# A change to a kernel

A Trainium2 kernel in Tile. Each change is traced through the code before it is run; then its result is given, and at the end why.

## The inputs

From the reference program:

~~~python
D_MODEL = 1024
BATCH = 1
SEQ = 1024
DEPTH = 2
GRID_W = 64
CTX_LEN = 256
N_MIXERS = 2
N_A = (DEPTH + N_MIXERS - 1) // N_MIXERS
N_B = DEPTH // N_MIXERS
LAST_CTX_READER = (DEPTH - 1) - ((DEPTH - 1) % N_MIXERS)
ALPHA = (2 * DEPTH) ** 0.25
BETA = (8 * DEPTH) ** -0.25
GLA_HEADS = 4
GLA_DK = D_MODEL // 2
GLA_DV = D_MODEL
GLA_DK_HEAD = GLA_DK // GLA_HEADS
GLA_DV_HEAD = GLA_DV // GLA_HEADS
GLA_RANK = 16
GLA_GATE_NORM = 16.0
GLA_CHUNK = GRID_W
GLA_Q_SCALE = GLA_DK_HEAD ** -0.5
GLA_CTX_COLS = GLA_DK + GLA_DV + 2 * GLA_RANK
GLA_IN = GLA_CTX_COLS + GLA_DK + GLA_DV
GM_WIDTH = 3 * D_MODEL
GM_GROUPS = 4
GM_CHUNK = 128
GM_ROWS_PER_CHUNK = GM_CHUNK // GRID_W
FFN_HIDDEN = -(-8 * D_MODEL // (3 * 256)) * 256
kernel_name = 'hybrid_gla_gmlp_prefix_dit'
_drawn_inputs = setup_inputs
def setup_inputs(seed: int = 0) -> dict:
    key = jax.random.key(seed)
    ks = jax.random.split(key, 24)
    D = D_MODEL
    def nrm(k, shape, s):
        return jax.random.normal(k, shape, jnp.float32) * s
    return {
        'x': nrm(ks[0], (BATCH, SEQ, D), 1.0),
        'c': nrm(ks[1], (BATCH, D), 1.0),
        'ctx': nrm(ks[2], (BATCH, CTX_LEN, D), 1.0),
        'c_ctx': nrm(ks[3], (D,), 1.0),
        'mod_w': nrm(ks[4], (DEPTH, D, 6 * D), 0.5 * D ** -0.5),
        'mod_b': nrm(ks[5], (DEPTH, 6 * D), 0.02),
        'ln_g': 1.0 + nrm(ks[6], (DEPTH, 2, D), 0.02),
        'ln_b': nrm(ks[7], (DEPTH, 2, D), 0.02),
        'gla_w_in': nrm(ks[8], (N_A, D, GLA_IN), D ** -0.5),
        'gla_w_decay': nrm(ks[9], (N_A, 2, GLA_RANK, GLA_DK), GLA_RANK ** -0.5),
        'gla_b_decay': 1.0 + nrm(ks[10], (N_A, 2, GLA_DK), 0.1),
        'gla_norm_g': 1.0 + nrm(ks[11], (N_A, GLA_DV_HEAD), 0.02),
        'gla_w_out': nrm(ks[12], (N_A, GLA_DV, D), BETA * GLA_DV ** -0.5),
        'gm_w_in': nrm(ks[13], (N_B, D, 2 * GM_WIDTH), D ** -0.5),
        'gm_ln_g': 1.0 + nrm(ks[14], (N_B, GM_WIDTH), 0.02),
        'gm_ln_b': nrm(ks[15], (N_B, GM_WIDTH), 0.02),
        'gm_w_s': nrm(ks[16], (N_B, GM_GROUPS, GM_CHUNK, GM_CHUNK), GM_CHUNK ** -0.5),
        'gm_b_s': 1.0 + nrm(ks[17], (N_B, GM_CHUNK, GM_GROUPS), 0.02),
        'gm_w_out': nrm(ks[18], (N_B, GM_WIDTH, D), BETA * GM_WIDTH ** -0.5),
        'ffn_w_gate': nrm(ks[19], (DEPTH, D, FFN_HIDDEN), D ** -0.5),
        'ffn_w_up': nrm(ks[20], (DEPTH, D, FFN_HIDDEN), D ** -0.5),
        'ffn_w_down': nrm(ks[21], (DEPTH, FFN_HIDDEN, D), BETA * FFN_HIDDEN ** -0.5),
    }
def setup_inputs(seed=0):
    import zlib
    import numpy as np
    out = dict(_drawn_inputs(seed))
    spreads = {}
    factors = {'ctx': 6.738,
     'c_ctx': 8.0,
     'mod_b': 4.215,
     'gla_w_decay': 4.64,
     'gla_b_decay': 8.0,
     'gla_norm_g': 39.487,
     'gm_ln_g': 47.88,
     'gm_ln_b': 50.073,
     'gm_b_s': 51.106}
    for name, (base, spread) in spreads.items():
        noise = np.random.default_rng([zlib.crc32(name.encode()), seed]).standard_normal(out[name].shape)
        drawn = base * np.exp(spread * noise) if base else spread * noise
        out[name] = __import__('jax').numpy.asarray(drawn.astype(out[name].dtype))
    for name, factor in factors.items():
        out[name] = (out[name] * factor).astype(out[name].dtype)
    return out
~~~

## The kernel

This version passes the check below. Parts that the changes do not touch are left out, as marked.

~~~python
import math
from contextlib import ExitStack
import concourse.bass as bass
import concourse.tile as tile
from concourse import mybir
from concourse._compat import with_exitstack
F32 = mybir.dt.float32
F32R = mybir.dt.float32r
U32 = mybir.dt.uint32
NOSYNC = mybir.DependencyInfo(mybir.DependencyClass.NoSync, mybir.DependencyReason.DATA)
AF = mybir.ActivationFunctionType
ALU = mybir.AluOpType
P = 128
D = 1024
NF = D // P
T = 1024
NT = T // P
LC = 256
NH = 4
# ... lines 20 to 24 left out
HID = 2816
NHID = HID // P
GMW = 3072
NGM = GMW // P
# ... lines 29 to 38 left out
BG = 2
EARLY = 4
BGR = 2
FBG = 2
VDEL = 2
OPEN = 1
LATE = 2
# ... lines 46 to 54 stand in the diff
def backbone(
    ctx: ExitStack,
    tc: tile.TileContext,
    x, c, ctx_in, c_ctx, mod_w, mod_b, ln_g, ln_b,
    gla_w_in, gla_w_decay, gla_b_decay, gla_norm_g, gla_w_out,
    gm_w_in, gm_ln_g, gm_ln_b, gm_w_s, gm_b_s, gm_w_out,
    ffn_w_gate, ffn_w_up, ffn_w_down,
    cst, tri, msk,
    out,
):
    nc = tc.nc
    V = nc.vector
    S = nc.scalar
    G = nc.gpsimd
# ... lines 69 to 71 left out
    rp = ctx.enter_context(tc.tile_pool(name="rp", bufs=6))
# ... lines 73 to 77 left out
    pm = ctx.enter_context(tc.tile_pool(name="pm", bufs=4, space=PSUM))
# ... lines 79 to 81 left out
    def nm(s):
        cnt[0] += 1
        return f"{s}_{cnt[0]}"
    def R(shape=(P, D), dt=F32):
        return rp.tile(list(shape), dt, tag="r", name=nm("raw"))
    def W(shape, dt=F32R):
        return wp.tile(list(shape), dt, tag="w", name=nm("w"))
    def Z(shape=(P, D), dt=F32, name="z"):
        return zp.tile(list(shape), dt, tag="z", name=nm(name))
    def SS(shape=(P, 512), dt=F32, name="s"):
        return sp.tile(list(shape), dt, tag="s", name=nm(name))
    def KK(shape=(P, P), dt=F32, name="k"):
        return kp.tile(list(shape), dt, tag="k", name=nm(name))
    def TT(n=8, name="t"):
        return tpool.tile([P, n], F32, tag="t", name=nm(name))
    def PM(shape=(P, 512)):
        return pm.tile(list(shape), F32, tag="pm", name=nm("pm"))
    def PA(shape=(P, 512)):
        return pa.tile(list(shape), F32, tag="pa", name=nm("pa"))
    def f32(ap):
        return ap.bitcast(F32)
    def sub_lo(lo, src, hi):
        V.tensor_tensor(out=lo, in0=src, in1=f32(hi), op=ALU.subtract)
    def mm3(ps, lhs, rhs, first, last):
        nc.tensor.matmul(ps, lhsT=lhs[0], rhs=rhs[0], start=first, stop=False)
        nc.tensor.matmul(ps, lhsT=lhs[0], rhs=rhs[1], start=False, stop=False)
        nc.tensor.matmul(ps, lhsT=lhs[1], rhs=rhs[0], start=False, stop=last)
    def mmf(ps, lhsT, rhs, first=True, last=True):
        nc.tensor.matmul(ps, lhsT=lhsT, rhs=rhs, start=first, stop=last)
# ... lines 111 to 120 left out
    ident = cst_t[:, 0:P]
# ... lines 122 to 125 left out
    ps = PA()
    nc.tensor.transpose(ps[:, 0:34], vec0[0:34, :], ident[0:34, 0:34])
    S.activation(cols0[:, 0:16].rearrange("p (f w) -> p f w", w=2),
                 ps[:, 0:16].rearrange("p (w f) -> p f w", w=2), AF.Silu)
# ... lines 130 to 132 left out
    def ada_acc(i, n):
        acc = Z(name="ada")
        brow = R()
        nc.sync.dma_start(brow[0:1, :], mod_b[i:i + 1, n * D:(n + 1) * D])
        for kt in range(NF):
            sc = cols0[:, 2 * kt:2 * kt + 1]
            raw = R()
            nc.sync.dma_start(raw, mod_w[i, kt * P:(kt + 1) * P, n * D:(n + 1) * D])
            if kt == 0:
                V.tensor_scalar(acc, raw, sc, None, op0=ALU.mult)
                V.tensor_tensor(out=acc[0:1, :], in0=acc[0:1, :], in1=brow[0:1, :], op=ALU.add)
            else:
                V.scalar_tensor_tensor(acc, raw, sc, acc, op0=ALU.mult, op1=ALU.add)
            if kt < NF - 1:
                yield
        return acc
    box = {}
    pending = []
    def background(steps):
        for _ in range(steps):
            if not pending:
                return
            try:
                next(pending[0])
            except StopIteration:
                pending.pop(0)
    def ada_col(acc, dst):
        ps = PA()
        for f in range(NF):
            mmf(ps[:, f:f + 1], acc[:, f * P:(f + 1) * P], ones[:, 0:1])
        V.tensor_copy(dst, ps[:, 0:NF])
    def ada_row(key, i, n):
        acc = yield from ada_acc(i, n)
        d = dr.tile([1, D], F32, name="row_" + key)
        for hh in range(2):
            sl = slice(hh * 512, (hh + 1) * 512)
            ps = PA()
            mmf(ps, ones, acc[:, sl])
            row = SS(name="grow")
            S.copy(row[0:1, :], ps[0:1, :])
            nc.sync.dma_start(d[:, sl], row[0:1, :])
        box[key] = d[0, :]
        yield
    def col_tile(name):
        return cp.tile([P, NF], F32, name=name)
    def next_cols(key, i, s, li, n_sh, n_sc):
        Sc, Bc = col_tile("S" + key), col_tile("B" + key)
        ada_col((yield from ada_acc(li, n_sh)), Bc)
        yield
        ada_col((yield from ada_acc(li, n_sc)), Sc)
        V.tensor_scalar(Sc, Sc, 1.0, None, op0=ALU.add)
        t = TT(name="lb")
        o = 48 + (i * 2 + s) * 8
        V.tensor_tensor(out=t[:, 0:NF], in0=cols1[:, o:o + 8], in1=Sc, op=ALU.mult)
        V.tensor_tensor(out=Bc, in0=Bc, in1=t[:, 0:NF], op=ALU.add)
        V.scalar_tensor_tensor(Sc, Sc, -0.5, cols1[:, 32 + o:40 + o], op0=ALU.mult, op1=ALU.mult)
        box[key] = (Sc, Bc)
# ... lines 190 to 194 left out
        for kt in range(NF):
# ... lines 196 to 207 left out
        ps = PA((P, NF, 2))
# ... lines 209 to 222 left out
    ps = PA()
# ... lines 224 to 227 left out
    def make_a(src, Sc, Bc, dst, n):
        w = n * P
        for f in range(NF):
# ... lines 231 to 235 left out
            hi, lo = dst(f)
# ... lines 237 to 246 left out
    def a_dst2(tp):
        half, o = tp // 2, (tp % 2) * 256
        return lambda f: tuple(A[half][p][f // 2][:, f % 2, o:o + 256] for p in range(2))
    def load2(src, tp):
        ts = []
# ... lines 252 to 270 left out
    def w_col(w, c0):
        raw = R((P, NF, P))
        nc.sync.dma_start(raw, w[:, c0:c0 + P].rearrange("(k p) c -> p k c", p=P))
        hi, lo = W((P, NF, P)), W((P, NF, P))
# ... lines 275 to 277 left out
    def w_blk(w, c0):
        his, los = [], []
        for g in range(2):
# ... lines 281 to 283 left out
            hi, lo = W((P, 4, 256)), W((P, 4, 256))
# ... lines 285 to 289 left out
    def w_down(w, j, grow, after=None, early=False):
        raw = Z(name="wraw") if early else R()
        load = nc.sync.dma_start(raw, w[j * P:(j + 1) * P, :])
        if early:
            queue_after(load, after)
        G.tensor_tensor(out=raw, in0=raw, in1=grow, op=ALU.mult)
        hi, lo = Z(dt=F32R, name="wd"), Z(dt=F32R, name="wd") if early else W((P, D))
# ... lines 297 to 304 left out
        for kt in range(NF):
            mm3(ps, [w[0][:, kt, :], w[1][:, kt, :]], rhs(kt), kt == 0, kt == NF - 1)
    def proj_tok(ps, wb, lhs):
        for kt in range(NF):
# ... lines 309 to 332 left out
        tc.add_manual_dep(pre.ins, after.ins.name, NOSYNC, reason="table set")
# ... lines 334 to 338 left out
    raw = R((P, NF, 32))
# ... lines 340 to 348 left out
        V.tensor_tensor(out=dst[64:96, :], in0=ps[64:96, :], in1=f32(dst[64:96, :]), op=ALU.subtract)
# ... lines 350 to 353 left out
    for half in range(2):
        ps = PM()
# ... lines 356 to 373 left out
    raw = R()
# ... lines 375 to 381 left out
    KQ = {}
    def qk_proj(c0, scale, key, half, ctile=None):
        tiles = KQ.setdefault(key, [None] * 4)
        for q in range(2):
            tiles[half * 2 + q] = Z((P, NH, 256), name=key)
        for h in range(NH):
# ... lines 388 to 390 left out
            for q in range(2):
                dst = tiles[half * 2 + q][:, h, :]
                src = ps[:, q * 256:(q + 1) * 256]
# ... lines 394 to 403 left out
        for vb in range(NH):
# ... lines 405 to 426 left out
    for _ in qk_proj(0, 1.0, "k", 1, kc):
        background(BG)
    ps = PM((P, LC))
    proj_col(ps, wa_v, ac_rhs)
    stack(ASC, ps, LC)
    for _ in v_proj(1, True):
        background(BG)
    def gates(d, stk, o):
        ps = PM()
# ... lines 436 to 438 left out
        after_set(S.activation(u, u, AF.Exp, scale=-1.0), expln)
        S.activation(u, u, AF.Ln, bias=1.0)
        V.scalar_tensor_tensor(u, ps, 0.0, u, op0=ALU.min, op1=ALU.subtract)
        g = Z((P, 2, 512), F32R, "g")
        S.copy(g[:, 0, :], u)
        G.tensor_tensor(out=g[:, 1, :], in0=u, in1=f32(g[:, 0, :]), op=ALU.subtract)
        return g
    def cums(ps, g, h, tmat):
        nc.tensor.matmul(ps, lhsT=g[:, 0, h * P:(h + 1) * P], rhs=tmat, start=True, stop=False)
        nc.tensor.matmul(ps, lhsT=g[:, 1, h * P:(h + 1) * P], rhs=tmat, start=False, stop=True)
# ... lines 449 to 459 left out
    def back_step(t):
        def put(new):
            Sb[t - 1] = new
        def load():
            vt = Z(name="vt")
            nc.sync.dma_start(vt, v_d[t * P:(t + 1) * P, :])
            return lambda h: vt[:, h * 256:(h + 1) * 256]
        return dict(d=1, stk=AS, o=t * P, old=lambda: Sb[t], put=put, v=load,
                    k=lambda h0, h1: kq("k", t, h0, h1))
    def chain(steps):
        def decay(s):
            s["g"] = gates(s["d"], s["stk"], s["o"])
        def keys(s):
            tmat, s["e0"], s["dl"] = ((TFK, 2, 1), (TBK, 0, 128))[s["d"]]
            E = s["E"] = Z((P, 4, 256), name="E")
# ... lines 475 to 490 left out
        def state(s):
            old, new, E = s["old"](), Z((P, NH, 256), name="S"), s["E"]
# ... lines 493 to 512 left out
    def rstd(ss, n, scale, eps, sqrt=False):
        v = TT(name="var")[:, 0:n]
        V.tensor_scalar(v, ss, scale, eps, op0=ALU.mult, op1=ALU.add)
# ... lines 516 to 528 left out
        V.scalar_tensor_tensor(y, w, 3.0, y, op0=ALU.subtract, op1=ALU.mult)
# ... lines 530 to 540 left out
    def stage1(n):
# ... lines 542 to 547 left out
        E = W((P, 8, P), F32)
# ... lines 549 to 554 left out
        V.tensor_tensor(out=Q[:, 1:4:2, :], in0=E[:, 1:4:2, :], in1=kh.to_broadcast([P, 2, P]), op=ALU.mult)
        V.tensor_tensor(out=Q[:, 4:6, :], in0=E[:, 4:6, :], in1=qh.to_broadcast([P, 2, P]), op=ALU.mult)
        G.tensor_tensor(out=Q[:, 6:7, :], in0=E[:, 6:7, :], in1=kh, op=ALU.mult)
        heads[n] = {"E": E, "Q": Q}
    def stage2(n):
# ... lines 560 to 564 left out
        nc.tensor.transpose(px[:, 2, :], Q[:, 3, :], ident)
        X = hd["X"] = KK(name="X")
        V.tensor_tensor(out=X, in0=px[:, 0, :], in1=diag2, op=ALU.mult)
        V.copy_predicated(X, msk_t, px[:, 1, :])
        kT = hd["kT"] = KK(name="kT")
        S.copy(kT, px[:, 2, :])
    def stage3(n):
        t, h = divmod(n, NH)
        hd, tk = heads.pop(n), tok[t]
        St.setdefault(0, S_ctx[0])
        if h == 0:
            tk["ssq"] = TT(name="ssq")
            if t < NT - 1:
                St[t + 1] = Z((P, NH, 256), name="S")
        if h % 2 == 0:
            tk["po"] = PA((P, 2, 256))
# ... lines 581 to 586 left out
        if t < NT - 1:
            pst = PA((P, 256))
            mmf(pst, hd["kT"], vh)
            V.scalar_tensor_tensor(St[t + 1][:, h, :], St[t][:, h, :], hd["E"][:, 2, P - 1:P], pst,
                                   op0=ALU.mult, op1=ALU.add)
        junk = SS((P, 256), name="junk")
        S.activation(junk, oh, AF.Square, accum_out=tk["ssq"][:, h:h + 1])
# ... lines 594 to 599 left out
    def row_tile(src, scale, after=None):
        row = Z(name="row")
        if scale == 1.0:
            queue_after(nc.sync.dma_start(row, src.partition_broadcast(P)), after)
            return row
        raw = R()
        nc.sync.dma_start(raw, src.partition_broadcast(P))
        queue_after(S.activation(row, raw, AF.Copy, scale=scale), after)
        return row
    def og_weights(fs, early=False):
        return [w_down(gla_w_out[0], f, box["g1t"], None, early) for f in fs]
    def og_lhs(fs, hl):
        for f in fs:
            hl.append([Z((P, T), F32R, "ogT") for _ in range(2)])
        for half in range(2):
            for f, h in zip(fs, hl):
                ps = PM()
                for q in range(4):
                    nc.tensor.transpose(ps[:, q * P:(q + 1) * P], OG[half * 4 + q][:, f * P:(f + 1) * P], ident)
                sl = slice(half * 512, (half + 1) * 512)
                col = norm_col[:, f % 2:f % 2 + 1]
                S.activation(h[0][:, sl], ps, AF.Copy, scale=col)
                V.scalar_tensor_tensor(h[1][:, sl], ps, col, f32(h[0][:, sl]), op0=ALU.mult, op1=ALU.subtract)
                yield
    def og_ops(fs):
        hl = []
        wds = box["wd0"] if fs[0] == 0 else og_weights(fs)
        return (lambda j, t: [hl[j][p][:, t * P:(t + 1) * P] for p in range(2)], wds, fs[0] == 0), og_lhs(fs, hl)
    og = {}
    def forward():
        stage0(0)
        for n in range(NS + 2):
            if n == NS - FR:
                box["g1t"] = row_tile(box["g1"], 1.0)
                box["wd0"] = []
            if n + FB in (NS, NS + FS):
                box["wd0"] += og_weights([len(box["wd0"])], True)
            if n == NS - 1:
                og["first"], og["steps"] = og_ops(OGB[0])
            if n >= NS + 2 - len(OGB[0]):
                next(og["steps"])
# ... lines 641 to 652 left out
            yield
    steps = ([ctx_step(1, 0), ctx_step(1, 1), ctx_step(0, 0), ctx_step(0, 1)]
             + [back_step(t) for t in range(NT - 1, 0, -1)])
    slots = chain(steps)
    fwd = forward()
    done, item = 0, 0
    for work in (qk_proj(CTX_COLS, Q_SCALE, "q", 1), qk_proj(0, 1.0, "k", 0), v_proj(0, False),
                 qk_proj(CTX_COLS, Q_SCALE, "q", 0)):
        for _ in work:
# ... lines 662 to 665 left out
            if item > 20 - LEADF:
                next(fwd)
            while done < (len(steps) + 3) * item // 20:
                next(slots, None)
# ... lines 670 to 672 left out
    for _ in fwd:
        pass
    DT0, DT1, MT = PM, PA, PA
    def down_tok(t, lhs, wds):
        res = []
        for ch in range(2):
# ... lines 679 to 682 left out
            res.append(ps)
        return res
    def add_acc(acc, pss):
        for ch in range(2):
            sl = slice(ch * 512, (ch + 1) * 512)
            V.tensor_tensor(out=acc[:, sl], in0=acc[:, sl], in1=pss[ch], op=ALU.add)
    def stats_tok(acc):
        st = kp.tile([P, 2, 6], F32, tag="st", name=nm("st"))
        for ch in range(2):
            V.bn_stats(out=st[:, ch, :], in_=acc[:, ch * 512:(ch + 1) * 512])
# ... lines 693 to 751 stand in the diff
        yield split(a22)
# ... lines 753 to 858 stand in the diff
            mean, y = stats_tok(a)
            if t in NV:
                V.tensor_scalar(a, a, mean, y, op0=ALU.subtract, op1=ALU.mult)
                return
            my = TT(name="my")[:, 0:1]
            V.scalar_tensor_tensor(my, mean, -1.0, y, op0=ALU.mult, op1=ALU.mult)
# ... lines 865 to 871 stand in the diff
    def finish_out(after):
        grow, brow = row_tile(ln_g[1, 1], -0.5, after), row_tile(ln_b[1, 1], 1.0, after)
        def norm(a, t):
            mean, y = stats_tok(a)
            cuts = 2 if t == NT - 1 else 1
            for n in range(cuts):
                w = D // cuts
                sl = slice(n * w, (n + 1) * w)
                V.scalar_tensor_tensor(a[:, sl], a[:, sl], mean, grow[:, sl], op0=ALU.subtract, op1=ALU.mult)
                V.scalar_tensor_tensor(a[:, sl], a[:, sl], y, brow[:, sl], op0=ALU.mult, op1=ALU.add)
                nc.sync.dma_start(out[0, t * P:(t + 1) * P, sl], a[:, sl])
        return norm, lambda half: iter(())
    def last_block(run, js, finish, units):
        run(js, range(4), True)
        first = finish(0)
        for n, t in enumerate(range(4, NT)):
            next(first, None)
            if n == 0:
                next(units, None)
            run(js, [t], True)
        for _ in first:
# ... lines 893 to 900 stand in the diff
        for _ in units:
            pass
    def residual(i, s, xn_d):
        def start(after):
            grow = row_tile(ln_g[i, s], -0.5 * ALPHA, after)
            for t in range(NT):
                acc[t] = Z(name="acc")
                queue_after(nc.sync.dma_start(acc[t], xn_d[t * P:(t + 1) * P, :]), after)
                V.tensor_tensor(out=acc[t], in0=acc[t], in1=grow, op=ALU.mult)
            brow = row_tile(ln_b[i, s], ALPHA, after)
            return lambda t: G.tensor_tensor(out=acc[t], in0=acc[t], in1=brow, op=ALU.add)
        return start
    def out_product(n, hidden, w_out, gate, fin, after, start, units):
        grow, wds = box.pop("opened", None) or (row_tile(box[gate], 1.0, after), {})
        hT = {}
        def prep(js):
            for j in js:
                if j not in wds:
                    wds[j] = w_down(w_out, j, grow, after=after)
                hT[j] = hidden(j, after, js is blocks[-1])
        def run(js, ts, last=False):
# ... lines 922 to 926 left out
            for t in ts:
                add_acc(acc[t], down_tok(t, lhs, [wds[j] for j in js]))
                if last:
                    norm(acc[t], t)
        sizes = SIZES[gate]
        blocks = [list(range(sum(sizes[:b]), sum(sizes[:b + 1]))) for b in range(len(sizes))]
# ... lines 933 to 941 left out
        last_block(run, blocks[-1], finish, units)
    def loaded(src):
        def hidden(j, after, apart):
            raw = R()
            nc.sync.dma_start(raw, src[j * P:(j + 1) * P, :])
            if apart:
                hs = [Z((P, 2, 512), F32R, "hT") for _ in range(2)]
                for h in range(2):
                    sl = raw[:, h * 512:(h + 1) * 512]
                    queue_after(S.copy(hs[h][:, 0], sl), after)
                    sub_lo(hs[h][:, 1], sl, hs[h][:, 0])
                return None, None, hs
            hi, lo = [Z((P, T), F32R, "hT") for _ in range(2)]
            queue_after(S.copy(hi, raw), after)
            sub_lo(lo, raw, hi)
            return hi, lo
        return hidden
    xn1 = dr.tile([T, D], F32, name="xn1")
    norm, finish = finish_next(0, 0, "SB1", xn1, box["F"])
    def og_run(ops, ts, last=False):
        lhs, wds, first = ops
        for t in ts:
            pss = down_tok(t, lhs, wds)
            if first:
                xt = R()
                nc.sync.dma_start(xt, x[0, t * P:(t + 1) * P, :])
                acc[t] = Z(name="acc")
                for ch in range(2):
                    sl = slice(ch * 512, (ch + 1) * 512)
                    V.scalar_tensor_tensor(acc[t][:, sl], xt[:, sl], ALPHA, pss[ch], op0=ALU.mult, op1=ALU.add)
            else:
                add_acc(acc[t], pss)
            if last:
# ... lines 975 to 996 stand in the diff
    h0_d = dr.tile([HID, T], F32, name="h0_d")
    h1_d = dr.tile([HID, T], F32, name="h1_d")
    xn2 = dr.tile([T, D], F32, name="xn2")
    xn3 = dr.tile([T, D], F32, name="xn3")
    for _ in og["steps"]:
        pass
    op = og["first"]
    for fs in OGB[1:]:
        nxt, steps = og_ops(fs)
        for t in range(NT):
            og_run(op, [t])
            for _ in range(2 * (t + 1) * len(fs) // NT - 2 * t * len(fs) // NT):
                next(steps)
        op = nxt
    pending += later[EARLY:]
    last_block(og_run, op, finish, ffn_units(0, h0_d, FBG))
    background(99)
    gw_in = gm_w_in[0]
    gv_d = dr.tile([T, GMW], F32, name="gv_d")
# ... lines 1016 to 1047 stand in the diff
                    if w_ == 0:
                        S.activation(vt[:, :, 0, :], q3(xs[0][n]), AF.Gelu)
                        V.tensor_tensor(out=vt[:, :, 1, :], in0=q3(r["p1"][n]), in1=q3(xs[1][n]), op=ALU.add)
                        S.activation(vt[:, :, 1, :], vt[:, :, 1, :], AF.Gelu)
                    else:
# ... lines 1053 to 1059 stand in the diff
                        gv_d[t0 * P:(t0 + 2) * P, c0 - GMW:c0 - GMW + 512].rearrange("(q p) c -> p q c", p=P),
                        vt.rearrange("p q a c -> p q (a c)"))
# ... lines 1062 to 1068 stand in the diff
    nc.sync.dma_start(bs_col, gm_b_s[0])
    per_g = NGM // GMG
    gm, vhs = {}, {}
    def v_stats():
        for t in range(NT):
            V.bn_aggr(out=mv[:, t, :], in_=gst[:, t])
        V.tensor_scalar(gr[:, 0, :], rstd(mv[:, :, 1], NT, 1.0, LN_EPS, True), -0.5, None, op0=ALU.mult)
        V.scalar_tensor_tensor(gr[:, 1, :], mv[:, :, 0], -1.0, gr[:, 0, :], op0=ALU.mult, op1=ALU.mult)
    def spatial_load(g):
        raw = gm[g] = KK(name="gw")
        nc.sync.dma_start(raw, gm_w_s[0, g])
    def spatial_turn(g):
        ps = PA((P, P))
        nc.tensor.transpose(ps, gm[g], ident)
        wT, dg = KK(name="wT"), KK(name="dg")
        V.tensor_copy(wT, ps)
        V.tensor_scalar(dg, ident, bs_col[:, g:g + 1], None, op0=ALU.mult)
        gm[g] = [wT, dg]
    def spatial_rows(g):
        wT, dg = gm[g]
        ps = PA((P, 2, P))
        mmf(ps[:, 0, :], ones, wT)
        mmf(ps[:, 1, :], ones, dg)
        rows = [KK(name="rows") for _ in range(2)]
# ... lines 1093 to 1095 left out
    def v_load(ct):
        vh = vhs[ct] = Z((P, NT, P))
        nc.sync.dma_start(vh, gv_d[:, ct * P:(ct + 1) * P].rearrange("(t p) c -> p t c", p=P))
    def v_norm(ct):
        vh = vhs[ct]
        for t in range(NT):
            S.activation(vh[:, t, :], vh[:, t, :], AF.Identity, scale=gr[:, 0, t:t + 1], bias=gr[:, 1, t:t + 1])
    def ready(u, g):
        if g is not None:
            spatial_turn(g)
        v_norm(2 * u)
        yield
        if g is not None:
            spatial_rows(g)
        v_norm(2 * u + 1)
        yield
        if u == GMW // 256 - 1:
            grow = row_tile(box["g3"], 1.0)
            box["opened"] = grow, {j: w_down(gm_w_out[0], j, grow) for j in range(OPEN)}
    def v_mix(ct, gu):
        wT, rs, rb = gm[ct // per_g]
        vh = vhs.pop(ct)
        bias = KK(name="bias")
        V.scalar_tensor_tensor(bias, rs, cols1[:, 24 + ct:25 + ct], rb,
                               op0=ALU.mult, op1=ALU.add)
        for half in range(2):
            pv = PA((P, 4, P))
            for q in range(4):
                mmf(pv[:, q, :], vh[:, half * 4 + q, :], wT)
            s = SS((P, 4, P), name="sv")
            V.scalar_tensor_tensor(s, pv, cols1[:, ct:ct + 1],
                                   bias.unsqueeze(1).to_broadcast([P, 4, P]), op0=ALU.mult, op1=ALU.add)
            sl = slice(half * 512, (half + 1) * 512)
            G.tensor_tensor(out=gu[:, sl], in0=gu[:, sl], in1=s.rearrange("p a c -> p (a c)"), op=ALU.mult)
    def v_next(u):
        if u == GMW // 256:
            return
        g = 2 * u // per_g if u == 0 else (2 * u + 2) // per_g
        g = g if g not in gm and g < GMG else None
        v_load(2 * u)
        v_load(2 * u + 1)
        if g is not None:
            spatial_load(g)
        slow.extend([VDEL, ready(u, g), 2])
# ... lines 1140 to 1160 stand in the diff
        'gm_w_out', 'ffn_w_gate', 'ffn_w_up', 'ffn_w_down']
_OUTS = [((1, T, D), 'float32')]
def _consts():
    import numpy as np
    i = np.arange(P)
    eye = np.eye(P, dtype=np.float32)
    cst = np.concatenate([eye, 1.0 + eye, np.ones((P, P), np.float32)], 1).astype(np.float32)
# ... lines 1168 to 1178 left out
def kernel(**inputs):
# ... lines 1180 to 1182 left out
    from concourse import mybir as _mybir
    from concourse.bass_utils import run_bass_kernel_spmd as _run
# ... lines 1185 to 1188 left out
    for name, a in given.items():
        a = _np.ascontiguousarray(a)
        arrays[f"in_{name}_dram"] = a
        args.append(nc.dram_tensor(f"in_{name}_dram", a.shape, _mybir.dt.from_np(a.dtype), kind="ExternalInput").ap())
    for i, (shape, dtype) in enumerate(_OUTS):
        dt = _mybir.dt.from_np(_np.dtype(dtype))
        args.append(nc.dram_tensor(f"out_{i}_dram", shape, dt, kind="ExternalOutput").ap())
# ... lines 1196 to 1199 left out
~~~

## The check

Each version is built for the chip and then run in the instruction-level simulator with its race detector on. The run must end, and the outputs must be finite and agree with the reference within bounds. A version can fail by a data race, a semaphore race, a deadlock, NaN or inf, wrong values, a read of memory that it has not written, or a refusal by the build. The simulator fills memory that was never written with NaN and refuses most reads of bytes that still belong to an earlier tile. Tile gives a tile its slot at its first write; tiles of one tag take their slots in the order in which the code first writes them, while other ready work may be reordered; a deadlock over slots is found when the kernel is built.

## Change 1, to the kernel above

~~~diff
--- before.py
+++ after.py
@@ -46,9 +46,10 @@
 LATES = (2, 0)
 LEADF = 2
 AHEAD = 17
-LEAD = 2
-GAP = 2
-DELAY = 4
+LEAD = 3
+LEADV = 2
+GAP = 1
+DELAY = 2
 OGB = [[0, 1], [2, 3], [4, 5, 6, 7]]
 SIZES = {"g2": [3] * 5 + [2, 5], "g3": [3] * 5 + [2, 2, 5], "g4": [3] * 5 + [2, 5]}
 @with_exitstack
@@ -693,59 +694,80 @@
         mv = TT(name="mv")
         V.bn_aggr(out=mv[:, 0:2], in_=st)
         return mv[:, 0:1], rstd(mv[:, 1:2], 1, 1.0, LN_EPS, True)
-    TI = {"T2": (0, 0), "T1": (0, 1), "T3": (1, 0), "T4": (1, 1)}
-    TB = [None, None]
-    def make_t(src, Sc, Bc, half):
-        b11 = [Z((P, 4, 256), F32R, "b11") for _ in range(2)]
-        b2 = [[Z((P, 2, 512), F32R, "b2") for _ in range(2)] for _ in range(2)]
-        tt = [[[Z((P, 2, 2, 256), F32R, "tt") for _ in range(2)] for _ in range(2)] for _ in range(2)]
-        TB[half] = (b11, b2, tt)
+    TB, KR = {}, {}
+    def new_op(name):
+        TB[name] = [[Z((P, 2, 512), F32R, "t" + name.lower()) for _ in range(2)] for _ in range(2)]
+    def turned(src, f):
+        ps = MT()
+        for t in range(4):
+            nc.tensor.transpose(ps[:, t * P:(t + 1) * P], src[t][:, f * P:(f + 1) * P], ident)
+        return ps
+    def make_first(src, Sc, Bc):
+        for g, name in enumerate(("B11", "B21")):
+            new_op(name)
+            KR[g] = [Z((P, 2, 512), F32, "kr") for _ in range(2)]
+            for f in range(4):
+                ff = g * 4 + f
+                S.activation(KR[g][f // 2][:, f % 2, :], turned(src, ff), AF.Identity,
+                             scale=Sc[:, ff:ff + 1], bias=Bc[:, ff:ff + 1])
+                if f % 2:
+                    hi, lo = [TB[name][p][f // 2] for p in range(2)]
+                    S.copy(hi, KR[g][f // 2])
+                    V.tensor_tensor(out=lo, in0=KR[g][f // 2], in1=f32(hi), op=ALU.subtract)
+                    yield
+    def make_second(src, Sc, Bc):
+        for name in ("T1", "T2", "T3", "B22", "T4"):
+            TB[name] = [[None] * 2 for _ in range(2)]
         for f in range(4):
             bs = []
             for g in range(2):
                 ff = g * 4 + f
-                ps = MT()
-                for t in range(4):
-                    nc.tensor.transpose(ps[:, t * P:(t + 1) * P], src[t][:, ff * P:(ff + 1) * P], ident)
                 bv = SS(name="bv")
-                S.activation(bv, ps, AF.Identity, scale=Sc[:, ff:ff + 1], bias=Bc[:, ff:ff + 1])
+                S.activation(bv, turned(src, ff), AF.Identity, scale=Sc[:, ff:ff + 1], bias=Bc[:, ff:ff + 1])
                 bs.append(bv)
             k1, k2 = bs
-            ta, tb = SS((P, 2, 256), name="ta"), SS((P, 2, 256), name="tb")
-            V.tensor_tensor(out=ta[:, 1, :], in0=k1[:, 256:512], in1=k1[:, 0:256], op=ALU.subtract)
-            V.tensor_tensor(out=tb[:, 0, :], in0=k2[:, 256:512], in1=k1[:, 256:512], op=ALU.subtract)
-            V.tensor_tensor(out=ta[:, 0, :], in0=k2[:, 256:512], in1=ta[:, 1, :], op=ALU.subtract)
-            V.tensor_tensor(out=tb[:, 1, :], in0=k2[:, 0:256], in1=ta[:, 0, :], op=ALU.subtract)
-            def split(dst, v, e):
-                S.copy(dst[0], v)
-                e.tensor_tensor(out=dst[1], in0=v, in1=f32(dst[0]), op=ALU.subtract)
-            fo = f % 2
-            split([b[:, f, :] for b in b11], k1[:, 0:256], G)
-            split([b2[p][f // 2][:, fo, :] for p in range(2)], k2, G)
-            split([tt[p][0][f // 2][:, :, fo, :] for p in range(2)], ta, V)
-            split([tt[p][1][f // 2][:, :, fo, :] for p in range(2)], tb, V)
+            o1, o2 = [KR[g][f // 2][:, f % 2, :] for g in range(2)]
+            t1, t2, t3 = [SS(name=n) for n in ("ta", "tb", "tc")]
+            sub = ALU.subtract
+            def split(name, v, e):
+                for p in range(2):
+                    if f % 2 == 0:
+                        TB[name][p][f // 2] = Z((P, 2, 512), F32R, "t" + name.lower())
+                hi, lo = [TB[name][p][f // 2][:, f % 2, :] for p in range(2)]
+                S.copy(hi, v)
+                e.tensor_tensor(out=lo, in0=v, in1=f32(hi), op=sub)
+            V.tensor_tensor(out=t1, in0=k1, in1=o1, op=sub)
+            V.tensor_tensor(out=t2, in0=k2, in1=t1, op=sub)
+            split("T2", t2, V)
+            split("T1", t1, V)
+            V.tensor_tensor(out=t3, in0=k2, in1=k1, op=sub)
+            V.tensor_tensor(out=t2, in0=o2, in1=t2, op=sub)
+            split("T3", t3, G)
+            split("B22", k2, G)
+            split("T4", t2, V)
             yield
-    def t_op(i, kt, half, p):
-        b11, b2, tt = TB[half]
-        if i == "B11":
-            return b11[p][:, kt, :]
-        if i in ("B21", "B22"):
-            o = 0 if i == "B21" else 256
-            return b2[p][kt // 2][:, kt % 2, o:o + 256]
-        m, w = TI[i]
-        return tt[p][m][kt // 2][:, w, kt % 2, :]
-    PROD = [("A11", "B11", 0), ("S2", "T2", 1), ("S1", "T1", 2), ("A12", "B21", 0),
-            ("S3", "T3", 1), ("S4", "B22", 2), ("A22", "T4", 1)]
-    def w_ops(blk, split):
-        a11, a12, a21, a22, s3 = blk
+    def t_op(i, kt, p):
+        return TB[i][p][kt // 2][:, kt % 2, :]
+    P1, P2 = ("A11", "B11", 0), ("A12", "B21", 0)
+    P3, P4 = ("S4", "B22", 2), ("A22", "T4", 1)
+    P5, P6, P7 = ("S1", "T1", 2), ("S2", "T2", 1), ("S3", "T3", 1)
+    PROD = [P1, P6, P5, P2, P7, P3, P4]
+    REST = [P6, P5, P7, P3, P4]
+    def w_ops(first, second, s3, split, lead):
+        a11, a12 = first()
         sub, add = ALU.subtract, ALU.add
         yield split(a11)
+        if lead:
+            yield split(a12)
+        a21, a22 = second()
+        s3 = s3()
         G.tensor_tensor(out=s3, in0=a11, in1=a21, op=sub)
         V.tensor_tensor(out=a21, in0=a21, in1=a22, op=add)
         V.tensor_tensor(out=a11, in0=a21, in1=a11, op=sub)
         yield split(a11)
         yield split(a21)
-        yield split(a12)
+        if not lead:
+            yield split(a12)
         G.tensor_tensor(out=a12, in0=a12, in1=a11, op=sub)
         yield split(s3)
         yield split(a12)
@@ -753,106 +775,111 @@
     slow = []
     def hp():
         return tc.high_priority(30)
-    def run_units(units):
-        ops = list(units[0][0]())
+    def step():
+        if slow:
+            slow[0] -= 1
+            if slow[0] < 0:
+                slow[0] = slow[2] - 1
+                if next(slow[1], 1) == 1:
+                    slow.clear()
+    def run_units(units, lead):
+        gens = [u[0](True) for u in units[:lead]] or [units[0][0](False)]
+        rs, xss = [{} for _ in units], [{} for _ in units]
+        def prod(n, p, op):
+            _, product, acc_of, _ = units[n]
+            xs, r = xss[n], rs[n]
+            new = p[2] not in xs
+            if new:
+                xs[p[2]] = acc_of(p[2])
+            product(xs[p[2]], op, p[1], new)
+            step()
+            def piece(k):
+                r[k] = [SS(name=k) for _ in xs[p[2]]]
+                return zip(r[k], xs[p[2]])
+            with hp():
+                if p is P1:
+                    for d, q in piece("p1"):
+                        box["p1"] = S.copy(d, q)
+                elif p is P6 or p is P7:
+                    for (d, q), b in zip(piece("u2" if p is P6 else "u3"), r["p1"]):
+                        V.tensor_tensor(out=d, in0=b, in1=q, op=ALU.add)
+                elif p is P5:
+                    for d, q in piece("e"):
+                        S.copy(d, q)
+        ops = [next(g) for g in gens]
         yield
-        for n, (_, product, accs, hs, use) in enumerate(units):
-            nxt = units[n + 1][0]() if n + 1 < len(units) else None
-            xs = accs()
-            x1, x2, x3 = xs
-            r, new, spare = {}, [], []
-            def piece(k, like):
-                if hs is None or len(hs) == 2:
-                    r[k] = [SS(name=k) for _ in like]
-                else:
-                    if not spare:
-                        t = SS(name=k)
-                        spare.extend([t[:, 256:512], t[:, 0:256]])
-                    r[k] = [spare.pop()]
-                return zip(r[k], like)
-            for m, (_, i, x) in enumerate(PROD):
-                product(xs[x], ops[m], i, m < 3)
-                if slow:
-                    slow[0] -= 1
-                    if slow[0] < 0:
-                        slow[0] = slow[2] - 1
-                        if next(slow[1], 1) == 1:
-                            slow.clear()
-                with hp():
-                    if m == 0:
-                        for d, q in piece("p1", x1):
-                            box["p0"], box["p1"] = box.get("p1"), S.copy(d, cut(q, hs))
-                    elif m == 1 or m == 4:
-                        for (d, q), p in zip(piece("u2" if m == 1 else "u3", x2), r["p1"]):
-                            V.tensor_tensor(out=d, in0=p, in1=cut(q, hs), op=ALU.add)
-                    elif m == 2:
-                        for d, q in piece("e", x3):
-                            S.copy(d, cut(q, hs))
-                if nxt is not None:
-                    new.append(next(nxt))
-            ops = new
-            use(xs, r)
+        if lead:
+            nxt = []
+            for n in range(lead):
+                prod(n, P1, ops[n])
+                nxt.append(next(gens[n]))
+            for n in range(lead):
+                prod(n, P2, nxt[n])
+            ops = []
             yield
-    def cut(t, hs):
-        if hs is None or len(hs) == 2:
-            return t
-        return t[:, hs[0] * 256:hs[0] * 256 + 256]
-    def unit_col(w, c0, hs, use):
-        def operands():
+        gen = gens[0]
+        for n, (_, _, _, use) in enumerate(units):
+            follow = None
+            if n + 1 < len(units):
+                follow = gens[n + 1] if n + 1 < lead else units[n + 1][0](False)
+            new = []
+            for m, p in enumerate(REST if n < lead else PROD):
+                while len(ops) <= m:
+                    ops.append(next(gen))
+                prod(n, p, ops[m])
+                if follow is not None and (n + 1 >= lead or m < 5):
+                    new.append(next(follow))
+            ops, gen = new, follow
+            use(xss[n], rs[n])
+            yield
+    def unit_col(w, c0, use):
+        def operands(lead):
             raws = []
-            for g in range(2):
-                raw = R((P, 4, 256))
-                nc.sync.dma_start(
-                    raw, w[g * 512:(g + 1) * 512, c0:c0 + 256].rearrange("(k p) c -> p k c", p=P))
-                raws.append(raw)
-            s3 = SS((P, 4, P), name="s3")
-            return w_ops((raws[0][:, :, 0:P], raws[1][:, :, 0:P], raws[0][:, :, P:256], raws[1][:, :, P:256], s3),
-                         split)
+            def load():
+                for g in range(2):
+                    raw = R((P, 4, 256))
+                    nc.sync.dma_start(
+                        raw, w[g * 512:(g + 1) * 512, c0:c0 + 256].rearrange("(k p) c -> p k c", p=P))
+                    raws.append(raw)
+                return [raw[:, :, 0:P] for raw in raws]
+            return w_ops(load, lambda: [raw[:, :, P:256] for raw in raws], lambda: SS((P, 4, P), name="s3"),
+                         split, lead)
         def split(src):
             op = W((P, 2, 4, P))
             S.copy(op[:, 0], src)
             sub_lo(op[:, 1], src, op[:, 0])
             return op
         def product(ps, op, i, first):
-            for h in hs:
-                o = ps[0][:, h * 256:(h + 1) * 256]
-                for kt in range(4):
-                    for n, (a, b) in enumerate(((0, 0), (0, 1), (1, 0))):
-                        nc.tensor.matmul(o, lhsT=op[:, a, kt, :], rhs=t_op(i, kt, h, b),
-                                         start=first and h == hs[0] and kt == 0 and n == 0, stop=kt == 3 and n == 2,
-                                         skip_group_check=True)
-        return operands, product, lambda: ([PM()], [PM()], [PA()]), hs, use
-    def halves(t, hs, w):
-        return t.rearrange("p (h w t) -> p h w t", h=len(hs), w=2)[:, :, w, :]
-    def h3(t, hs):
-        return cut(t, hs).rearrange("p (h t) -> p h t", t=256)
-    def r3(t):
-        return t.rearrange("p (h t) -> p h t", t=256)
-    def act_blocks(func, ga, gb, xs, r, hs):
-        S.activation(halves(ga, hs, 0), h3(xs[0][0], hs), func)
-        V.tensor_tensor(out=halves(gb, hs, 0), in0=r3(r["p1"][0]), in1=h3(xs[1][0], hs), op=ALU.add)
-        last = G.tensor_tensor(out=halves(gb, hs, 1), in0=r3(r["u3"][0]), in1=r3(r["e"][0]), op=ALU.add)
-        V.tensor_tensor(out=halves(ga, hs, 1), in0=r3(r["u2"][0]), in1=h3(xs[2][0], hs), op=ALU.add)
-        S.activation(halves(ga, hs, 1), halves(ga, hs, 1), func)
+            for kt in range(4):
+                for n, (a, b) in enumerate(((0, 0), (0, 1), (1, 0))):
+                    nc.tensor.matmul(ps[0], lhsT=op[:, a, kt, :], rhs=t_op(i, kt, b),
+                                     start=first and kt == 0 and n == 0, stop=kt == 3 and n == 2,
+                                     skip_group_check=True)
+        return operands, product, lambda x: [(PM, PM, PA)[x]()], use
+    def half(t, w):
+        return t[:, w * 512:(w + 1) * 512]
+    def act_blocks(func, ga, gb, xs, r):
+        S.activation(half(ga, 0), xs[0][0], func)
+        V.tensor_tensor(out=half(gb, 0), in0=r["p1"][0], in1=xs[1][0], op=ALU.add)
+        last = G.tensor_tensor(out=half(gb, 1), in0=r["u3"][0], in1=r["e"][0], op=ALU.add)
+        V.tensor_tensor(out=half(ga, 1), in0=r["u2"][0], in1=xs[2][0], op=ALU.add)
+        S.activation(half(ga, 1), half(ga, 1), func)
         S.activation(gb, gb, func)
         return last
-    def mul_blocks(ga, gb, xs, r, hs):
+    def mul_blocks(ga, gb, xs, r):
         def mul(e, dst, in1):
             e.tensor_tensor(out=dst, in0=dst, in1=in1, op=ALU.mult)
-        mul(V, halves(ga, hs, 0), h3(xs[0][0], hs))
+        mul(V, half(ga, 0), xs[0][0])
         for k, x, g, w in (("p1", 1, gb, 0), ("u2", 2, ga, 1)):
             t = r[k][0]
-            V.tensor_tensor(out=t, in0=t, in1=cut(xs[x][0], hs), op=ALU.add)
-            mul(V, halves(g, hs, w), r3(t))
+            V.tensor_tensor(out=t, in0=t, in1=xs[x][0], op=ALU.add)
+            mul(V, half(g, w), t)
         t = r["u3"][0]
         G.tensor_tensor(out=t, in0=t, in1=r["e"][0], op=ALU.add)
-        mul(G, halves(gb, hs, 1), r3(t))
-    def store_rows(dst, c0, ga, gb, hs):
-        sl = slice(hs[0] * 512, (hs[-1] + 1) * 512)
-        nc.sync.dma_start(dst[c0:c0 + P, sl], ga)
-        nc.sync.dma_start(dst[c0 + P:c0 + 2 * P, sl], gb)
-    def unit_order(n):
-        return [(0, [0]), (0, [1])] + [(u, [0, 1]) for u in range(1, n)]
+        mul(G, half(gb, 1), t)
+    def store_rows(dst, c0, ga, gb):
+        nc.sync.dma_start(dst[c0:c0 + P, :], ga)
+        nc.sync.dma_start(dst[c0 + P:c0 + 2 * P, :], gb)
     acc = [None] * NT
     def finish_next(i, s, key, xn_d, after):
         def norm(a, t):
@@ -865,7 +892,7 @@
             S.activation(a, a, AF.Identity, scale=y, bias=my)
         def finish(half):
             ts = range(half * 4, half * 4 + 4)
-            yield from make_t([acc[t] for t in ts], *box[key], half)
+            yield from (make_first, make_second)[half]([acc[t] for t in ts], *box[key])
             for t in ts:
                 nc.sync.dma_start(xn_d[t * P:(t + 1) * P, :], acc[t])
         return norm, finish
@@ -893,8 +920,7 @@
             pass
         second = finish(1)
         slow.extend([DELAY, second, GAP])
-        for _ in range(box["lead"]):
-            next(units, None)
+        next(units, None)
         slow.clear()
         for _ in second:
             pass
@@ -975,22 +1001,18 @@
                 norm(acc[t], t)
     def ffn_units(i, h_d, steps):
         tiles = {}
-        def gate(u, hs):
+        def gate(u):
             def use(xs, r):
-                if len(hs) == 1:
-                    tiles[u] = [SS(name="gate"), SS(name="gate")]
-                else:
-                    tiles[u] = [Z(name="gate"), Z(name="gate")]
-                box["last"] = act_blocks(AF.Silu, *tiles[u], xs, r, hs)
-            return unit_col(ffn_w_gate[i], u * 256, hs, use)
-        def up(u, hs):
+                tiles[u] = [Z(name="gate"), Z(name="gate")]
+                box["last"] = act_blocks(AF.Silu, *tiles[u], xs, r)
+            return unit_col(ffn_w_gate[i], u * 256, use)
+        def up(u):
             def use(xs, r):
-                mul_blocks(*tiles[u], xs, r, hs)
-                store_rows(h_d, u * 256, *tiles[u], hs)
+                mul_blocks(*tiles[u], xs, r)
+                store_rows(h_d, u * 256, *tiles[u])
                 background(steps)
-            return unit_col(ffn_w_up[i], u * 256, hs, use)
-        box["lead"] = LEAD
-        return run_units([k(u, hs) for u, hs in unit_order(HID // 256) for k in (gate, up)])
+            return unit_col(ffn_w_up[i], u * 256, use)
+        return run_units([k(u) for u in range(HID // 256) for k in (gate, up)], LEAD)
     def ffn_down(i, h_d, key, ln, xn_d, fin, units):
         out_product(NHID, loaded(h_d), ffn_w_down[i], key, fin, box["last"],
                     residual(*ln, xn_d), units)
@@ -1016,32 +1038,30 @@
     gu_d = dr.tile([GMW, T], F32, name="gu_d")
     NVB = GMW // 512
     gst = cp.tile([P, NT, NVB, 6], F32, name="gst")
-    def unit_tok(w, c0, vb, hs):
+    def unit_tok(w, c0, vb):
         def load(g, o):
             raw = R((P, 4, 256))
             nc.sync.dma_start(raw, w[g * 512:(g + 1) * 512, c0 + o:c0 + o + 256].rearrange("(k p) c -> p k c", p=P))
             return raw
-        def operands():
-            return w_ops((load(0, 0), load(1, 0), load(0, 256), load(1, 256), Z((P, 4, 256), name="s3")), split)
+        def operands(lead):
+            return w_ops(lambda: [load(0, 0), load(1, 0)], lambda: [load(0, 256), load(1, 256)],
+                         lambda: Z((P, 4, 256), name="s3"), split, lead)
         def split(src):
             hi, lo = W((P, 4, 256)), W((P, 4, 256))
             S.copy(hi, src)
             sub_lo(lo, src, hi)
             return hi, lo
         def product(ps, op, i, first):
-            for hi_, h in enumerate(hs):
+            for h in range(2):
                 for q in range(2):
-                    o = ps[hi_][:, q * 256:(q + 1) * 256]
+                    o, t = ps[h][:, q * 256:(q + 1) * 256], h * 2 + q
                     for kt in range(4):
                         for n, (a, b) in enumerate(((0, 0), (0, 1), (1, 0))):
-                            nc.tensor.matmul(o, lhsT=t_op(i, kt, h, b)[:, q * P:(q + 1) * P], rhs=op[a][:, kt, :],
+                            nc.tensor.matmul(o, lhsT=t_op(i, kt, b)[:, t * P:(t + 1) * P], rhs=op[a][:, kt, :],
                                              start=first and q == 0 and kt == 0 and n == 0, stop=kt == 3 and n == 2,
                                              skip_group_check=True)
-        nh = len(hs)
-        def accs():
-            return [PM() for _ in range(nh)], [PM() for _ in range(nh)], [PA() for _ in range(nh)]
         def use(xs, r):
-            for n, h in enumerate(hs):
+            for n in range(2):
                 for w_ in range(2):
                     vt = Z((P, 2, 2, 256), name="gv")
                     q3 = lambda t: t.rearrange("p (s c) -> p s c", s=2)
@@ -1053,7 +1073,7 @@
                         V.tensor_tensor(out=vt[:, :, 0, :], in0=q3(r["u2"][n]), in1=q3(xs[2][n]), op=ALU.add)
                         G.tensor_tensor(out=vt[:, :, 1, :], in0=q3(r["u3"][n]), in1=q3(r["e"][n]), op=ALU.add)
                         S.activation(vt, vt, AF.Gelu)
-                    t0 = h * 4 + w_ * 2
+                    t0 = w_ * 4 + n * 2
                     for q in range(2):
                         V.bn_stats(out=gst[:, t0 + q, vb, :], in_=vt[:, q].rearrange("p a c -> p (a c)"))
                     nc.sync.dma_start(
@@ -1062,7 +1082,7 @@
             if vb == NVB - 1:
                 v_stats()
                 v_next(0)
-        return operands, product, accs, None, use
+        return operands, product, lambda x: [(PM, PM, PA)[x]() for _ in range(2)], use
     mv = cp.tile([P, NT, 2], F32, name="gmv")
     gr = cp.tile([P, 2, NT], F32, name="grs")
     bs_col = cp.tile([P, GMG], F32, name="bs_col")
@@ -1140,21 +1160,18 @@
     def unit_u(u):
         def use(xs, r):
             ga, gb = Z(name="gu"), Z(name="gu")
-            box["last"] = act_blocks(AF.Gelu, ga, gb, xs, r, [0, 1])
+            box["last"] = act_blocks(AF.Gelu, ga, gb, xs, r)
             v_mix(2 * u, ga)
             v_mix(2 * u + 1, gb)
-            store_rows(gu_d, u * 256, ga, gb, [0, 1])
+            store_rows(gu_d, u * 256, ga, gb)
             v_next(u + 1)
-        return unit_col(gw_in, u * 256, [0, 1], use)
+        return unit_col(gw_in, u * 256, use)
     def gm_units():
-        box["lead"] = 1
-        return run_units([unit_tok(gw_in, GMW + vb * 512, vb, hs)
-                          for vb, hs in [(0, [0]), (0, [1])] + [(b, [0, 1]) for b in range(1, NVB)]]
-                         + [unit_u(u) for u in range(GMW // 256)])
+        return run_units([unit_tok(gw_in, GMW + vb * 512, vb) for vb in range(NVB)]
+                         + [unit_u(u) for u in range(GMW // 256)], LEADV)
     ffn_down(0, h0_d, "g2", (0, 0), xn1, lambda after: finish_next(0, 1, "SB2", xn2, after), gm_units())
     out_product(NGM, loaded(gu_d), gm_w_out[0], "g3", lambda after: finish_next(1, 0, "SB3", xn3, after),
                 box["p1"], residual(0, 1, xn2), ffn_units(1, h1_d, 0))
-    box["lead"] = 0
     ffn_down(1, h1_d, "g4", (1, 0), xn3, finish_out, iter(()))
 _INS = ['x', 'c', 'ctx', 'c_ctx', 'mod_w', 'mod_b', 'ln_g', 'ln_b', 'gla_w_in', 'gla_w_decay',
         'gla_b_decay', 'gla_norm_g', 'gla_w_out', 'gm_w_in', 'gm_ln_g', 'gm_ln_b', 'gm_w_s', 'gm_b_s',
~~~

### Trace

1. The diff, hunk by hunk.
   - Constants: `LEAD = 3`, `LEADV = 2`, `GAP = 1`, `DELAY = 2`.
   - `make_t` becomes `make_first` and `make_second`. The token split is now 0:512 against 512:1024. The operands `TB[...]` and the saved `KR` are Z tiles (tag "z"); `bv`, `ta`, `tb`, `tc` are SS tiles.
   - `t_op`, the `P1`..`P7` tuples, `PROD`, `REST`, and `w_ops(first, second, s3, split, lead)`, which now loads lazily.
   - `run_units` with `step`, `prod` and a lead phase: tags "r", "w", "z", "s", "pm", "pa".
   - `unit_col`, `half`, `act_blocks`, `mul_blocks`, `store_rows`: full 512-column accumulators, no `hs`.
   - `finish_next` picks the function by half; `last_block` does a single `next(units, None)` in the slow phase.
   - `ffn_units`, `unit_tok`, `unit_u`, `gm_units`: adapted to the new signatures, and `t0 = w_ * 4 + n * 2`.

2. Algebra of the right operand. `t1 = k1 - o1` is B12-B11, `t2 = k2 - t1` is T2, `t3 = k2 - k1`, and the second `t2 = o2 - t2` is B21-T2. The removed lines formed `ta[:,1]`, `ta[:,0]`, `tb[:,0]`, `tb[:,1]` as the same four differences. The overwrite of `t2` in place follows `split("T2", t2, V)`, and Tile tracks that dependency. The values agree.

3. Order of the left operands. With `lead` false the yields are a11, S2 (a11), S1 (a21), a12, S3, S4 (a12), a22, matching `PROD = [P1, P6, P5, P2, P7, P3, P4]`. With `lead` true they are a11, a12, then S2, S1, S3, S4, a22, so after two are taken five remain for the five entries of `REST`. The guard `m < 5` takes exactly five from a lead follower. At the hand-over from lead to ordinary, five are taken and `while len(ops) <= m` fetches the other two. No generator is over-run.

4. Names before reads. `B11` and `B21` are written by `make_first`, which `last_block` drives to its end (`for _ in first`) before the lead products. P1 and P2 read only those two names, so starting them while `second` is being fed by `step()` is sound. P6 reads `T2` after `for _ in second` when the generator resumes from its second `yield`. Closed.

5. Token indices. In `unit_tok`, `t = h * 2 + q` selects a 128-token piece of a 512-token half, and output block w holds tokens `w*512`. `t0 = w_ * 4 + n * 2` gives 0, 4, 2, 6 for (n, w) = (0,0), (0,1), (1,0), (1,1). Consistent with the store of rows `t0*P:(t0+2)*P`.

6. PSUM slots for the FFN lead. `pm` has `bufs=4` and one tag. For `unit_col`, `acc_of(0)` is one PM. P1 and P2 share index 0, so the lead holds 3 PM. For n=0, P6 asks for `acc_of(1)`, the fourth. `use(0)` frees both of that unit's before n=1 asks again. This fits: 3 + 1 = 4.

7. PSUM slots for the gMLP lead. `unit_tok` returns `[(PM, PM, PA)[x]() for _ in range(2)]`, two PM for index 0 and two for index 1. With `LEADV = 2` the trips are:
   - `prod(0, P1)`: PM 1, 2 (xs[0] of unit 0).
   - `prod(1, P1)`: PM 3, 4 (xs[0] of unit 1).
   - P2 on both units: `new` is false, no allocation.
   - n=0, m=0, `prod(0, P6)`: index 1 is new, PM 5, 6 wanted, with four slots.

   Can slots come free? Unit 1's pair is read last in `use` for n=1, far later. Unit 0's pair is last read by `S.activation(vt[:, :, 0, :], q3(xs[0][n]), AF.Gelu)` in `use(0)`. Is that read ready early? The value is complete after P2, and other ready work may be reordered, so the question needs the tag orders.

8. Following that reordering. The Gelu of `xs[0][0]` is the first write of the Z tile `vt` for (n=0, w=0). Taking the favourable case that it moves ahead, PM 5 gets a slot. PM 6 then needs `xs[0][1]` released, whose Gelu is the first write of `vt` for (n=1, w=0).
   - Z order in the code puts `vt` (n=0, w=1) before it. That tile's first write is `V.tensor_tensor(out=vt[:, :, 0, :], in0=q3(r["u2"][n]), in1=q3(xs[2][n]), op=ALU.add)`.
   - It reads `xs[2][0]` after P3 has accumulated there. P3 must wait for the `e` copies of `xs[2]`, made at P5.
   - `e` tiles are SS, and in SS order they follow both `u2` tiles. The second `u2` is written from `xs[1][1]`, which is PM 6.

   So PM 6 waits for a chain that begins with PM 6. The cycle closes even under the generous reordering.

9. The R slots, separately. `rp` has `bufs=6`, and `R` uses only tag "r". `unit_tok` loads a11 and a12 as two R tiles in `first()`, and a21 and a22 as two more in `second()`. The lead holds 2 + 2 = 4. At n=0, m=0, `ops.append(next(gen))` runs unit 0's `second()`: 6 held. After the product, `new.append(next(follow))` runs unit 1's `second()`: R 7 and 8.
   - Which of unit 0's four can be released? Its a11 tile is last read by `G.tensor_tensor(out=a12, in0=a12, in1=a11, op=sub)`. That first-writes no tile, so it may be hoisted: one slot, taken by R 7.
   - The a21, a12 and a22 tiles each end in a `split`, which first-writes W tiles. Those W tiles come in the code after the W tiles of unit 1's first `next(follow)`, `split(a11)`.
   - That split needs `V.tensor_tensor(out=a21, in0=a21, in1=a22, op=add)`, hence R 8.

   R 8 waits on W tiles ordered behind tiles that need R 8. A second cycle, independent of the first.

10. The R slots of the FFN lead. Three `unit_col` units load 3 x 2 = 6 tiles, and each tile serves a11/a21 or a12/a22, so `second()` loads nothing. Unit 3 first asks when n=2, after unit 0's `w_ops` has finished during n=0. `background(steps)` is first called in `use` of n=1, by which point units 0 and 1 have finished their operands. No cycle.

11. Z capacity. At the end `make_second` holds 8 + 20 operand tiles plus the last `KR` tiles; the removed code held 28. The pool's `bufs` line is left out, so the sum cannot be formed. The finding does not rest on it.

12. Weighing. The arithmetic, indices and FFN lead close. The gMLP lead asks for six PM of four and eight R of six, with the releases behind the requests in tag order. Both are fixed by the code on every schedule and would be met when the build assigns slots, ahead of any run. The forecast is a deadlock over slots.

Verdict before the run: it deadlocks (chance of passing: 4 in 100).

### Result

The version deadlocked.

~~~text
DeadlockException: Deadlock detected!
Tile raw_2091_11856 (needed by I-11857, InstDMACopy from kernel.py::1044) is waiting for a slot of tag 'r' of pool 'rp' (bufs=6); all of that tag's slots are held by raw_1971_11164, raw_1974_11170, raw_1975_11172, raw_2081_11788, raw_2082_11790, raw_2090_11854.
Tile pm_2087_11801 (needed by I-11826, InstMatmult from kernel.py::1060) is waiting for a slot of tag 'pm' of pool 'pm' (bufs=4); all of that tag's slots are held by pm_2022_11429, pm_2027_11486, pm_2028_11487, pm_2086_11800.
If the tiles on a line above must be live at the same time, raise bufs= for their tag or give some of them another tag.
  line 1213, in kernel: with _tile.TileContext(nc) as tc:
~~~

## Trying a fix

Steps 7 to 9 found both cycles: pm_2087 is PM 6, behind four held `pm` slots; raw_2091 is R 8, behind six held `r` slots. Here the count `LEADV = 2` and the interleaved hand-over pulls yield: lead one unit and drain its generator before `follow`.

~~~diff
--- before.py
+++ after.py
@@ -48,5 +48,5 @@
 AHEAD = 17
 LEAD = 3
-LEADV = 2
+LEADV = 1
 GAP = 1
 DELAY = 2
@@ -824,7 +824,6 @@
                 follow = gens[n + 1] if n + 1 < lead else units[n + 1][0](False)
             new = []
+            ops.extend(gen)
             for m, p in enumerate(REST if n < lead else PROD):
-                while len(ops) <= m:
-                    ops.append(next(gen))
                 prod(n, p, ops[m])
                 if follow is not None and (n + 1 >= lead or m < 5):
~~~

One lead unit holds two PM, and P6 brings them to four. Draining each generator first puts its remaining R and W requests before the follower's, so both tags are used up in the order of the products. The FFN hand-over changes too, but its products keep their order. The left-out `bufs` of the Z, W and SS pools, and a later fault hidden by this deadlock, remain the risk. Chance of passing: 80 in 100.

The patched version passed the check.

The run confirms that both hunks together remove the deadlock; the patched version was not run on a chip. It cures the fault. That the interleaved pulls must yield is unproven: neither hunk ran alone, and with `LEADV = 1` the drain's need rests on left-out `bufs`. Given up is the second lead unit in gMLP; the two `step()` calls that the gMLP lead keeps do not reach `second` with `DELAY = 2`, where the third and fourth of change 1 did. The FFN lead stays three.

## Why change 1 failed

The rule, stated under "The check": tiles of one tag are first written in code order, so a first write that is held up also blocks the later tiles of its tag, and a release behind one of them cannot come. Before the change no product of a unit came ahead of the previous unit's last, a gMLP unit opened at most four PM tiles, and each unit's operands were drawn before the next unit's began.

On a chip. The build stops while the instructions are being ordered, so no program exists and nothing reaches a chip.

The trace in hindsight. The forecast was right. Steps 7 to 9 decided it. Step 8 foresaw that the fifth PM tile gets a slot and the sixth does not, and step 9 foresaw the same for the seventh and eighth R tiles; the message shows both.

The patched version contains neither cycle, but its two hunks ran only together, so the run does not say which is needed for the R cycle. There the FFN lead of steps 6 and 10 and the Z capacity, which step 11 left open, also fit. Draining each generator first changes the order of operands in the FFN lead too, so the pass does not prove those steps for the failing version.

To carry over. When a change starts one unit's work before another's is complete, count each shared tag's live tiles at the hand-over. Where they exceed `bufs`, check whether a release that the waiting tile needs depends on that tile, directly or through first writes held up behind its users in their tag's order.
